# A change to a kernel

A Trainium2 kernel in raw Bass. Each change is traced through the code before it is run; then its result is given, and at the end why.

## The inputs

From the reference program:

~~~python
D_MODEL = 1024
BATCH = 1
SEQ = 1024
DEPTH = 2
N_META = 16
N_A_LAYERS = DEPTH // 2
N_B_LAYERS = DEPTH - N_A_LAYERS
POOL_WINDOWS = (2, 4, 8, 16)
N_POOL_GROUPS = len(POOL_WINDOWS)
POOL_GROUP_DIM = D_MODEL // N_POOL_GROUPS
HEAD_DIM = 64
N_Q_HEADS = D_MODEL // HEAD_DIM
N_KV_HEADS = max(1, N_Q_HEADS // 8)
GROUP = N_Q_HEADS // N_KV_HEADS
ATTN_DIM = N_Q_HEADS * HEAD_DIM
KV_DIM = N_KV_HEADS * HEAD_DIM
WINDOW = 128
BLOCK = 128
N_BUCKETS = 32
MAX_DISTANCE = 128
D_FF = (((8 * D_MODEL + 2) // 3 + 255) // 256) * 256
EPS = 1e-6
PAD_FRONT = (-N_META) % BLOCK
DEPTH_2 = 1
D_MIX = D_MODEL
D_A = D_MIX // 2
D_B = D_MIX - D_A
HEAD_A = 64
G_A = D_A // HEAD_A
HEAD_B = 64
H_B = D_B // HEAD_B
CHUNK = 128
DECAY_RANK = 64
ICLR_RANK = 64
LN_EPS = 1e-5
GN_EPS = 64e-5
ALPHA = (2 * DEPTH_2) ** 0.25
BETA = (8 * DEPTH_2) ** -0.25
N_COLS_A = 3 * D_A
N_COLS_B = 4 * D_B + DECAY_RANK + ICLR_RANK
N_COLS = N_COLS_A + N_COLS_B
_drawn_inputs = setup_inputs
def setup_inputs(seed=0):
    out = dict(first_inputs(seed))
    for name, value in second_inputs(seed + 1).items():
        if name != "x":
            out[name + "_2"] = value
    return out
def setup_inputs(seed=0):
    import zlib
    import numpy as np
    out = dict(_drawn_inputs(seed))
    spreads = {}
    factors = {'b_k': 24.984,
     'b_q': 3.522,
     'sinks': 8.0,
     'ln_v_g_2': 6.254,
     'ln_v_b_2': 28.554,
     'w_up_2': 4.854,
     'k_k_2': 25.876,
     'gn_g_2': 8.0,
     'gn_b_2': 42.921,
     'ln_b_2': 2.858,
     'b_spatial_2': 3.606}
    for name, (base, spread) in spreads.items():
        noise = np.random.default_rng([zlib.crc32(name.encode()), seed]).standard_normal(out[name].shape)
        drawn = base * np.exp(spread * noise) if base else spread * noise
        out[name] = __import__('jax').numpy.asarray(drawn.astype(out[name].dtype))
    for name, factor in factors.items():
        out[name] = (out[name] * factor).astype(out[name].dtype)
    return out
~~~

## The kernel

This version passes the check below. Parts that the changes do not touch are left out, as marked.

~~~python
import concourse.bass as bass
from concourse import mybir
from contextlib import ExitStack, contextmanager
from itertools import count, groupby
f32 = mybir.dt.float32
f32r = mybir.dt.float32r
ALU = mybir.AluOpType
ACT = mybir.ActivationFunctionType
P = 128
D = 1024
KC = D // P
SEQ = 1024
# ... lines 13 to 182 left out
def pool_stage(b, fetch, residual, store, post_gain, pre_gain, bias):
    nc, ins = b.nc, b.ins
    G = len(POOLS)
    N = len(TILES_META)
    BANDS = C_MBAND - C_BAND
    XS = 6
    with b.stage() as ctx:
# ... lines 190 to 193 left out
        xn = b.sb(ctx, "xn", [P, 2, D])
        gpost = b.sb(ctx, "gpost", [P, D])
        gpre = b.sb(ctx, "gpre", [P, D])
        scale = b.sb(ctx, "pool_scale_rows", [P, D])
# ... lines 198 to 206 left out
        tp = b.ps(ctx, "pool_tp", [P, KC, P])
# ... lines 208 to 229 left out
        with nc.Block() as block:
            @block.sync
            def _(sp):
# ... lines 233 to 237 left out
                def keep(t):
                    sp.wait_ge(s["x"], t + 1)
                    sp.dma_start(store[cols(t), :], b.Y[0:rows(t), t]).then_inc(s["stored"], 16)
# ... lines 241 to 245 left out
                sp.dma_start(scale[:, :], rows_of(ins["pool_scale"][0])).then_inc(s["weights"], 16)
                load(2)
                sp.dma_start(gpost[:, :], rows_of(post_gain)).then_inc(s["gains"], 16)
                load(3)
                sp.dma_start(gpre[:, :], rows_of(pre_gain)).then_inc(s["gains"], 16)
                sp.dma_start(b.ident[:, :], ins["cst"][:, C_ID:C_ID + P]).then_inc(s["gains"], 16)
# ... lines 252 to 260 left out
                sp.wait_ge(s["stored"], 16 * N)
# ... lines 262 to 275 left out
            def _(act):
                act.wait_ge(s["eps"], 1)
                def square(t, src, row, total, root):
# ... lines 279 to 281 left out
                    act.activation(st[0:r, row + 1, t:t + 1], st[0:r, row, t:t + 1], ACT.Sqrt, bias=b.eps[0:r], scale=1.0 / D).then_inc(s[root], 1)
# ... lines 283 to 287 left out
                for k in range(N + 5):
# ... lines 289 to 306 left out
                    if 0 <= t < N:
                        act.wait_ge(s["tp"], t + 1)
                        act.activation(placed(b.XH, t), gathered(turned(t), t), ACT.Copy).then_inc(s["xh"], 1)
# ... lines 310 to 312 left out
            def _(dve):
# ... lines 314 to 316 left out
                def low(t):
                    if 0 <= t < N:
                        dve.wait_ge(s["xh"], t + 1)
                        dve.tensor_tensor(placed(b.XL, t), gathered(turned(t), t), placed(b.XH, t).bitcast(f32), ALU.subtract).then_inc(s["xl"], 1)
                inverted(0)
                inverted(1)
                for k in range(N + 5):
# ... lines 324 to 326 left out
                    if 0 <= t < N:
                        r = rows(t)
                        dve.wait_ge(s["ss1"], t + 1)
                        dve.wait_ge(s["gains"], 48)
                        dve.tensor_tensor(b.Y[0:r, t], mx[0:r, t % 2], gpost[0:r], ALU.mult).then_inc(s["xg"], 1)
                        dve.wait_ge(s["sd1"], t + 1)
                        dve.reciprocal(st[0:r, 5, t:t + 1], st[0:r, 4, t:t + 1]).then_inc(s["r1"], 1)
                        dve.wait_ge(s["r1"], t + 1)
                        dve.wait_ge(s["xg"], t + 1)
                        dve.scalar_tensor_tensor(b.Y[0:r, t], b.Y[0:r, t], st[0:r, 5, t:t + 1], xin[0:r, t % XS], ALU.mult, ALU.add).then_inc(s["x"], 1)
                    t = k - 3
                    if 0 <= t < N:
                        r = rows(t)
                        dve.wait_ge(s["sd2"], t + 1)
                        dve.reciprocal(st[0:r, 8, t:t + 1], st[0:r, 7, t:t + 1]).then_inc(s["r2"], 1)
                        dve.wait_ge(s["r2"], t + 1)
                        if t >= 2:
                            dve.wait_ge(s["tp"], t - 1)
                        dve.scalar_tensor_tensor(xn[0:r, t % 2], b.Y[0:r, t], st[0:r, 8, t:t + 1], gpre[0:r], ALU.mult, ALU.mult).then_inc(s["xn"], 1)
# ... lines 346 to 350 left out
                    if k == 0:
                        dve.wait_ge(s["weights"], 48)
                        for c in range(2 * G):
                            dve.scalar_tensor_tensor(wraw[:, c], wraw[:, c], gmix[:, c:c + 1], scale[:, 256 * (c // 2):256 * (c // 2 + 1)], ALU.mult, ALU.mult).then_inc(s["wg"], 1)
# ... lines 355 to 362 left out
            def _(pe):
# ... lines 364 to 369 left out
                for k in range(N + 4):
# ... lines 371 to 391 left out
                    if 0 <= t < N:
                        r = rows(t)
                        if t == 0:
                            pe.wait_ge(s["gains"], 48)
                            bias.emptied(pe)
                        pe.wait_ge(s["xn"], t + 1)
                        if t == N - 3:
                            pe.wait_ge(s["pl"], N)
                        elif t > N - 3:
                            pe.wait_ge(s["xg"], t + 1)
                        elif t:
                            pe.wait_ge(s["xl"], t)
                        for f in range(KC):
                            last = pe.transpose(turned(t)[:, f, 0:r], xn[0:r, t % 2, f * P:(f + 1) * P], b.ident[0:r, 0:r])
                        last.then_inc(s["tp"], 1)
                    t = k - 1
                    if 0 <= t < N:
                        r = rows(t)
                        pe.wait_ge(s["pl"], t + 1)
                        if t >= 2:
                            pe.wait_ge(s["xg"], t - 1)
# ... lines 413 to 422 left out
class Tail:
    STEPS = 5
    def __init__(self, b, ctx, name, tiles, residual, store, post_gain, pre_gain=None, modulate=None, cols=None,
                 ready=None, junk=None, tp=None, sole=False, loads=2, slots=2, lag_2=2, lag_h=3, lag_l=None):
        self.b, self.tiles, self.residual, self.store = b, tiles, residual, store
        self.post_gain, self.pre_gain, self.modulate = post_gain, pre_gain, modulate
        self.loads, self.slots, self.N = loads, slots, len(tiles)
        self.lag_2, self.lag_h, self.lag_l = lag_2, lag_h, lag_l or slots + 2
        self.cols = cols or (lambda t: slice(tiles[t][0], tiles[t][0] + tiles[t][1]))
        self.ready = ready or (lambda eng, t: None)
        self.sole = sole
        self.rx = b.sb(ctx, name + "rx", [P, loads, D])
        self.junk = junk if junk is not None else b.sb(ctx, name + "junk", [P, D])
        self.xn = b.sb(ctx, name + "xn", [P, 2, D])
        self.gpost = b.sb(ctx, name + "gpost", [P, D])
        self.gpre = b.sb(ctx, name + "gpre", [P, D]) if pre_gain is not None else None
        self.scale = b.sb(ctx, name + "scale", [P, KC]) if modulate else None
        self.shift = b.sb(ctx, name + "shift", [P, KC]) if modulate else None
# ... lines 441 to 447 stand in the diff
        sp.dma_start(self.gpost[:, :], rows_of(self.post_gain)).then_inc(s, 16)
        self.gains = 16
        if self.gpre is not None:
            sp.dma_start(self.gpre[:, :], rows_of(self.pre_gain)).then_inc(s, 16)
            self.gains += 16
        if self.modulate:
            sp.dma_start(self.scale[:, :], self.modulate[0].rearrange("(k p) -> p k", p=P), allow_slow_non_contiguous=True).then_inc(s, 16)
            sp.dma_start(self.shift[:, :], self.modulate[1].rearrange("(k p) -> p k", p=P), allow_slow_non_contiguous=True).then_inc(s, 16)
            self.gains += 32
    def load(self, sp, t):
        r = self.tiles[t][1]
        if t >= self.loads:
            sp.wait_ge(self.s["x"], t - self.loads + 1)
        sp.dma_start(self.rx[0:r, t % self.loads], self.residual(t)).then_inc(self.s[f"rx{t % self.loads}"], 16)
    def keep(self, sp, t):
        c, r = self.tiles[t]
        sp.wait_ge(self.s["x"], t + 1)
        sp.dma_start(self.store[c:c + r, :], self.b.Y[0:r, t]).then_inc(self.s["stored"], 16)
    def sync(self, sp):
        ahead = self.loads - 1
# ... lines 468 to 473 left out
        sp.wait_ge(self.s["stored"], 16 * self.N)
    def gpsimd(self, pool):
        for t in range(0 if self.sole else self.N):
            s, r, Y = self.s, self.tiles[t][1], self.b.Y
            pool.wait_ge(s[f"rx{t % self.loads}"], 16 * (t // self.loads + 1))
            pool.wait_ge(s["xg"], t + 1)
            pool.tensor_tensor(Y[0:r, t], Y[0:r, t], self.rx[0:r, t % self.loads], ALU.add).then_inc(s["x"], 1)
    def _square(self, act, t, row, total, root):
# ... lines 482 to 484 left out
        act.activation(st[0:r, row + 1, t:t + 1], st[0:r, row, t:t + 1], ACT.Sqrt, bias=self.b.eps[0:r], scale=1.0 / D).then_inc(self.s[root], 1)
# ... lines 486 to 490 left out
    def scalar_first(self, act, t):
        if 0 <= t < self.N:
            self.ready(act, t)
            self._square(act, t, 0, "ss1", "sd1")
    def scalar_kept(self, act, t, i):
        s, st, half = self.s, self.st, slice(512, D)
        self.ready(act, t)
        act.activation(self.junk[:, half], self.b.Y[:, t, half], ACT.Square, accum_out=st[:, 6, t:t + 1]).then_inc(s["kept"], 1)
        act.wait_ge(s["kept"], i + 1)
        act.activation(st[:, 7, t:t + 1], st[:, 6, t:t + 1], ACT.Identity, bias=self.b.eps[:, :], scale=1.0 / D).then_inc(s["root"], 1)
    def scalar_late(self, act, t, bank, i):
        s, st = self.s, self.st
        act.activation(self.junk[:, 0:512], bank, ACT.Square, accum_out=st[:, 0, t:t + 1]).then_inc(s["ss1"], 1)
        act.wait_ge(s["ss1"], t + 1)
        act.wait_ge(s["root"], i + 1)
        act.activation(st[:, 1, t:t + 1], st[:, 0, t:t + 1], ACT.Sqrt, bias=st[:, 7, t:t + 1], scale=1.0 / D).then_inc(s["sd1"], 1)
    def vector_late(self, dve, t, bank, first):
        s, st, Y = self.s, self.st, self.b.Y
        dve.wait_ge(s["sd1"], t + 1)
        dve.reciprocal(st[:, 2, t:t + 1], st[:, 1, t:t + 1]).then_inc(s["r1"], 1)
        dve.wait_ge(s["r1"], t + 1)
        first(dve.scalar_tensor_tensor(Y[:, t, 0:512], bank, st[:, 2, t:t + 1], self.gpost[:, 0:512], ALU.mult, ALU.mult))
        dve.scalar_tensor_tensor(Y[:, t, 512:D], Y[:, t, 512:D], st[:, 2, t:t + 1], self.gpost[:, 512:D], ALU.mult, ALU.mult).then_inc(s["xg"], 1)
        dve.wait_ge(s[f"rx{t % self.loads}"], 16 * (t // self.loads + 1))
        dve.wait_ge(s["xg"], t + 1)
        dve.tensor_tensor(Y[:, t], Y[:, t], self.rx[:, t % self.loads], ALU.add).then_inc(s["x"], 1)
    def scalar_second(self, act, t):
        if 0 <= t < self.N and not self.modulate:
            act.wait_ge(self.s["x"], t + 1)
            self._square(act, t, 3, "ss2", "sd2")
    def scalar_scaled(self, act, t):
        s = self.s
        if 0 <= t < self.N and not self.modulate and self.gpre is None and not self.diagonal:
            r = self.tiles[t][1]
            act.wait_ge(s["r2"], t + 1)
            if t >= 2:
                act.wait_ge(s["tp"], t - 1)
            act.activation(self.xn[0:r, t % 2], self.b.Y[0:r, t], ACT.Copy, scale=self.st[0:r, 5, t:t + 1]).then_inc(s["xn"], 1)
    def scalar_high(self, act, t):
        s = self.s
        if 0 <= t < self.N:
            r = self.tiles[t][1]
            if self.modulate and t == 0:
                act.wait_ge(s["gains"], self.gains)
            if self.modulate and t >= 2:
                act.wait_ge(s["xl"], t - 1)
            for i, f in enumerate(self._halves(t)):
# ... lines 538 to 546 stand in the diff
            return self.xn[:, t % 2].rearrange("p (k t) -> p k t", t=P)[:, f]
        return self.tp[:, t % self.slots, f, 0:self.tiles[t][1]]
    def vector(self, dve, k):
        if self.sole:
            self.vector_low(dve, k - self.lag_l)
        self.vector_first(dve, k)
        if self.lag_2 == 1:
            self.vector_second(dve, k - 1)
        if not self.sole:
            self.vector_low(dve, k - self.lag_l)
        if self.lag_2 > 1:
            self.vector_second(dve, k - self.lag_2)
    def vector_first(self, dve, t):
        s, st, Y = self.s, self.st, self.b.Y
        if t == 0:
            dve.wait_ge(s["gains"], self.gains)
        if 0 <= t < self.N:
            r = self.tiles[t][1]
            self.ready(dve, t)
            dve.wait_ge(s["sd1"], t + 1)
            dve.reciprocal(st[0:r, 2, t:t + 1], st[0:r, 1, t:t + 1]).then_inc(s["r1"], 1)
            dve.wait_ge(s["r1"], t + 1)
            dve.scalar_tensor_tensor(Y[0:r, t], Y[0:r, t], st[0:r, 2, t:t + 1], self.gpost[0:r], ALU.mult, ALU.mult).then_inc(s["xg"], 1)
            if self.sole:
                dve.wait_ge(s[f"rx{t % self.loads}"], 16 * (t // self.loads + 1))
                dve.wait_ge(s["xg"], t + 1)
                dve.tensor_tensor(Y[0:r, t], Y[0:r, t], self.rx[0:r, t % self.loads], ALU.add).then_inc(s["x"], 1)
    def _halves(self, t):
        return [slice(0, KC)] if t + 1 < self.N else [slice(0, KC // 2), slice(KC // 2, KC)]
    def vector_low(self, dve, t):
        if 0 <= t < self.N:
            r, o = self.tiles[t][1], self.cols(t)
            for i, f in enumerate(self._halves(t)):
                dve.wait_ge(self.s["xh"], t + i + 1)
                dve.tensor_tensor(self.b.XL[:, f, o], self._turned(t, f), self.b.XH[:, f, o].bitcast(f32), ALU.subtract).then_inc(self.s["xl"], 1)
    def vector_second(self, dve, t):
        s, st, Y, xn = self.s, self.st, self.b.Y, self.xn
# ... lines 584 to 586 left out
        if not self.modulate:
            dve.wait_ge(s["sd2"], t + 1)
            dve.reciprocal(st[0:r, 5, t:t + 1], st[0:r, 4, t:t + 1]).then_inc(s["r2"], 1)
            if self.diagonal:
                dve.wait_ge(s["r2"], t + 1)
                if t >= 2:
                    dve.wait_ge(s["tp"], t - 1)
                dve.tensor_scalar(xn[0:r, t % 2, 0:r], self.b.ident[0:r, 0:r], st[0:r, 5, t:t + 1], None, ALU.mult).then_inc(s["xn"], 1)
            if self.gpre is not None:
                dve.wait_ge(s["r2"], t + 1)
# ... lines 597 to 602 stand in the diff
        s, r = self.s, self.tiles[t][1]
        src = self.b.Y[0:r, t] if self.modulate or self.diagonal else self.xn[0:r, t % 2]
# ... lines 605 to 611 stand in the diff
            for f in range(half.start, half.stop):
                if self.diagonal:
                    last = pe.matmul(self.tp[:, t % self.slots, f, 0:r], src[:, f * P:(f + 1) * P], self.xn[0:r, t % 2, 0:r], start=True, stop=True)
                else:
                    last = pe.transpose(self.tp[:, t % self.slots, f, 0:r], src[:, f * P:(f + 1) * P], self.b.ident[0:r, 0:r])
            last.then_inc(s["tp"], 1)
HALF_Q = NQ // 2
QUARTER = 4 * P
def strassen_ffn(b, fetch, name, layer, off, NS, make_tail, first_gain):
    nc, ins = b.nc, b.ins
    half = 512 + off // 2
    W = half // NS
    N = NQ - 2
# ... lines 625 to 632 left out
    FIRST_TILE = 1 if off else 0
    with b.stage() as ctx:
        ps = b.ps(ctx, name + "ps", [P, 8, 512])
        with ExitStack() as early:
# ... lines 637 to 645 left out
            md_odd = b.sb(early, name + "md", [P, D]) if off else None
            mt = b.sb(early, name + "mt", [P, 2, META]) if off else None
# ... lines 648 to 651 left out
        strips = b.sb(ctx, name + "strips", [P, 512]) if off else None
        Y = b.Y[:, :, :].rearrange("p t d -> p (t d)")
# ... lines 654 to 659 left out
        md = (Y[:, 15 * QUARTER:15 * QUARTER + D], md_odd[:, :]) if off else None
# ... lines 661 to 677 left out
        tp = ps[:, bank_b[0]:bank_b[0] + 4].rearrange("p (s c) (f t) -> p s (c f) t", s=2, t=P)
# ... lines 679 to 684 left out
        tail = make_tail(ctx, out_ready, tp)
# ... lines 686 to 715 left out
        AHEAD = 3
# ... lines 717 to 719 left out
        def loads(n):
# ... lines 721 to 782 left out
        LATE = range(FIRST_TILE + 4, FIRST_TILE + 8)
        kept_at = {P4_FIRST + 5 + i: i for i in range(4)}
        SPLIT_AT = P3_FIRST + 5
        with nc.Block() as block:
            @block.sync
            def _(sp):
# ... lines 789 to 927 left out
                sp.wait_ge(tail.s["stored"], 16 * tail.N)
# ... lines 929 to 946 left out
            def _(act):
# ... lines 948 to 1056 left out
                def keep_and_load(t):
                    tail.keep(act, t)
                    if t + tail.loads < tail.N:
                        tail.load(act, t + tail.loads)
# ... lines 1061 to 1065 left out
                done = {P1_FIRST + AHEAD: (P1_FIRST - 1, bank_b, 0, 0), P6_FIRST + AHEAD: (P6_FIRST - 1, bank_b, 1, 1), P3_FIRST + AHEAD: (P3_FIRST - 1, bank_a, 0, 1)}
                for n in range(BEFORE, len(steps)):
                    if n in done:
                        copies(*done[n])
                    if off and n == 7:
# ... lines 1071 to 1073 left out
                    if off and n == P1_FIRST + 2:
# ... lines 1075 to 1089 left out
                    if n in kept_at:
                        tail.scalar_kept(act, LATE[kept_at[n]], kept_at[n])
                    if n == SPLIT_AT + 1:
                        if first_gain:
                            act.wait_ge(s["first"], 1)
                        else:
                            act.wait_ge(b.s_first, 16 * b.fetched)
                        act.activation(b.first_high[:, :], b.first[:, :], ACT.Copy).then_inc(s["first"], 1)
                    step_high(n)
                for k in range(6):
                    if k < 4:
                        act.wait_ge(s["pd"], tile_done(LAST, k))
# ... lines 1102 to 1111 stand in the diff
            def _(dve):
                def classical_low():
                    for k in range(2):
                        f = slice(2 * P * k, 2 * P * (k + 1))
                        dve.wait_ge(s["chi"], k + 1)
                        dve.tensor_tensor(low[0][:, 0, f], b.first[:, f], high[0][:, 0, f].bitcast(f32), ALU.subtract).then_inc(s["clo"], 1)
                    for k in range(2):
                        f = slice(2 * P * k, 2 * P * (k + 1))
                        dve.wait_ge(s["chi"], k + 3)
                        dve.tensor_tensor(low[0][:, 6, f], raw[0][:, 6, f], high[0][:, 5, f].bitcast(f32), ALU.subtract).then_inc(s["clo"], 1)
# ... lines 1122 to 1128 left out
                def classical_hidden(q):
                    for i in range(2):
                        dve.wait_ge(s["g1"], 2 * q + i + 1)
                        dve.wait_ge(s["cls"], 4 * q + 3 + i)
                        if q:
                            dve.wait_ge(s_st[0][i], 16 * q)
                            if off:
# ... lines 1136 to 1139 left out
                def whole(out, k, i):
                    dve.tensor_tensor(out, quarter(b.XH, k, i).bitcast(f32), quarter(b.XL, k, i).bitcast(f32), ALU.add).then_inc(s["sv"], 1)
# ... lines 1142 to 1148 left out
                def made_sums(par, i, wait, a_at, b_at, c_at):
# ... lines 1150 to 1156 left out
                    dve.tensor_tensor(x[:, 2], x[:, 5], x[:, 0], ALU.add).then_inc(s["t"], 1)
# ... lines 1158 to 1171 left out
                def pair_sums(i, m):
                    dve.wait_ge(s["h"], 2 * i + 8)
                    dve.tensor_tensor(tm[:, 1, 0], tm[:, 0, 2], tm[:, 1, 2], ALU.add).then_inc(s["hs"], 1)
# ... lines 1175 to 1182 left out
                def body(i, par, m, wait=True, more=True, pair=True):
# ... lines 1184 to 1192 left out
                    dve.tensor_tensor(tm[:, par, 1], tm[:, par, 1], group(C_GROUP), ALU.add).then_inc(s["c"], 1)
# ... lines 1194 to 1200 left out
                    dve.tensor_tensor(tm[:, par, 2], tm[:, par, 2], group(a_group(par)), ALU.add).then_inc(s["c"], 1)
# ... lines 1202 to 1206 left out
                    dve.tensor_tensor(tm[:, par, 0], tm[:, par, 0], group(C_GROUP), ALU.add).then_inc(s["c"], 1)
# ... lines 1208 to 1267 left out
                def first_pair():
# ... lines 1269 to 1272 left out
                    dve.tensor_tensor(a21, a21, a22, ALU.add).then_inc(s["zs"], 1)
# ... lines 1274 to 1277 left out
                def add_out(first, banks, half_rows, feature, ev):
                    for t in range(4):
# ... lines 1280 to 1282 left out
                        dve.tensor_tensor(y, y, ps[:, banks[t]], ALU.add).then_inc(s["acc"], 1)
                def run():
                    done = {P5_FIRST + AHEAD: (P5_FIRST - 1, bank_a, 0, 0, 0), P7_FIRST + AHEAD: (P7_FIRST - 1, bank_b, 0, 1, 8), P4_FIRST + AHEAD: (P4_FIRST - 1, bank_a, 1, 1, 4)}
                    for n in range(3, len(steps)):
# ... lines 1287 to 1292 left out
                        if n in done:
                            add_out(*done[n])
# ... lines 1295 to 1307 left out
                        if n in low_at:
                            tail.vector_low(dve, low_at[n])
# ... lines 1310 to 1313 left out
                            dve.wait_ge(s["first"], 2 if first_gain else 1)
                            dve.tensor_tensor(b.first_low[:, :], b.first[:, :], b.first_high[:, :].bitcast(f32), ALU.subtract).then_inc(s["first"], 1)
                        if n + 1 < len(steps):
                            step_sums(n + 1)
                        step_low(n)
                    for n in sorted(low_at):
                        if n >= len(steps):
                            tail.vector_low(dve, low_at[n])
                    for k in range(6):
                        if k < 4:
# ... lines 1324 to 1331 stand in the diff
                run()
            @block.tensor
            def _(pe):
                def matmul3(o, wh, wl, xh, xl, first, last):
                    pe.matmul(o, wh, xh, start=first, stop=False, skip_group_check=True)
                    pe.matmul(o, wh, xl, start=False, stop=False, skip_group_check=True)
                    return pe.matmul(o, wl, xh, start=False, stop=last, skip_group_check=True)
                def classical_part(q, upper, i, ks):
                    for k in ks:
# ... lines 1341 to 1362 left out
                def classical_second():
# ... lines 1364 to 1368 left out
                    if off:
# ... lines 1370 to 1383 left out
                def product(p, par, g, fresh):
                    xh, xl = operand(p)
                    for n in range(NS):
                        t = slice(W * n, W * (n + 1))
                        for k in range(4):
                            f = slice(P * k, P * (k + 1))
                            last = matmul3(ps[:, NS * g + n, 0:W], high[par][:, p, f], low[par][:, RAW[p], f], xh[:, k, t], xl[:, k, t], fresh and k == 0, k == 3)
# ... lines 1391 to 1435 left out
                def emptied(p, t):
                    if p == "P2" and off and t >= 2:
                        pe.wait_ge(s["c"], 3 * N)
                    if p == "P1":
                        pe.wait_ge(s["c"], 3 * N)
                        pe.wait_ge(s["g2"], N)
                        if off:
# ... lines 1443 to 1456 left out
                for n in range(LAST):
# ... lines 1458 to 1470 left out
                    if n in (BOTH, BOTH + 1):
                        continue
# ... lines 1473 to 1477 left out
                    if off and n == 1:
                        meta_pair(N // 2 - 1)
                    if off and n == 7:
                        pe.wait_ge(s["strips"], 4)
                        for y in range(2):
                            if y:
                                pe.wait_ge(s["msum"], 2)
                            for x in range(2):
                                at = slice(32 * x + 64 * y, 32 * x + 64 * y + META)
                                pe.matmul(ps[0:META, bank_a[x]], b.ident[at, at], strips[at], start=(y == 0), stop=(y == 1)).then_inc(s["msum"], 1)
                for t in range(4):
                    for n in range(LAST, len(steps)):
                        if t == 0:
# ... lines 1491 to 1497 stand in the diff
        pass
    def gpsimd(self, pool):
        pass
    def scalar(self, act):
        pass
    def scalar_step(self, act, m):
        pass
    def vector(self, dve, m):
        pass
    def tensor(self, pe, m):
        pass
PIECES = KC // 2
def project_features(b, fetch, name, chunks, small, evac_act, evac_dve=None, raws=3, guests=(), banks=4, within=False, ready_split=False):
    M = len(chunks)
    units = [(m, n, c0, w) for m in range(M) for n, (c0, w) in enumerate(chunks[m][1])]
# ... lines 1513 to 1515 left out
    for m, (_, _, gain) in enumerate(chunks):
# ... lines 1517 to 1523 left out
    with b.stage(within) as ctx:
# ... lines 1525 to 1528 left out
        s = {n: b.sem(ctx, name + n) for n in ("r0", "r1", "r2", "small", "gained", "hi", "lo", "unit", "act", "dve")}
# ... lines 1530 to 1539 left out
        with b.nc.Block() as block:
# ... lines 1541 to 1633 left out
            def _(pe):
                done = s["dve"] if evac_dve else s["act"]
                for m in range(M):
# ... lines 1637 to 1640 left out
                    for us in ([of[0]] if m == 0 else [[u] for u in of[m]]):
                        for k in range(KC):
# ... lines 1643 to 1647 left out
                            for u in us:
                                _, n, c0, w = units[u]
                                if u >= banks and k == 0:
                                    pe.wait_ge(done, u - banks + 1)
                                o = pr[:, u % banks, 0:w]
                                xh, xl = b.XH[:, k, c0:c0 + w], b.XL[:, k, c0:c0 + w]
# ... lines 1654 to 1660 left out
def project_tokens(b, fetch, name, weights, parts, small, evac, on_act=False, slots=2, raws=3, make_tail=None, order=None, side=None, ready_split=False):
# ... lines 1662 to 1664 left out
    with b.stage() as ctx:
# ... lines 1666 to 1669 left out
        s = {n: b.sem(ctx, name + n) for n in ("r0", "r1", "r2", "k1", "small", "hi", "lo", "left", "unit", "out")}
        src = weights.rearrange("(k p) f -> p k f", p=P)
        tail = make_tail(ctx, lambda eng, t: eng.wait_ge(s["out"], (parts - 1) * NT + t + 1)) if make_tail else None
# ... lines 1673 to 1675 left out
        with b.nc.Block() as block:
# ... lines 1677 to 1702 left out
            def _(act):
                def split(c, first=0, end=NP):
                    for i in range(c * NP + first, c * NP + end):
# ... lines 1706 to 1715 left out
                        if c >= slots:
                            if k + 2 < KC:
                                act.wait_ge(s["left"], (NP - 1) * (c - slots) + k // 2 + 1)
                            else:
                                act.wait_ge(s["unit"], NT * (c - slots + 1))
                        act.activation(wH[:, c % slots, k:k + 2], raw[:, i % raws], ACT.Copy).then_inc(s["hi"], 1)
# ... lines 1722 to 1742 left out
            def _(dve):
                def split(c, first=0, end=NP):
                    for i in range(c * NP + first, c * NP + end):
# ... lines 1746 to 1752 left out
                        dve.tensor_tensor(wL[:, c % slots, k:k + 2], raw[:, i % raws], wH[:, c % slots, k:k + 2].bitcast(f32), ALU.subtract).then_inc(s["lo"], 1)
# ... lines 1754 to 1777 left out
            def _(pe):
                def product(c, t, k):
# ... lines 1780 to 1783 left out
                    xh, xl = (x[:, k, P * t:P * (t + 1)] for x in (b.XH, b.XL))
# ... lines 1785 to 1841 left out
    def tensor(self, pe):
        pe.wait_ge(self.s_in, 32)
        pe.wait_ge(self.s_neg, 1)
        pe.matmul(self.pb, self.rel[:, :], self.hot[:, :], start=True, stop=True).then_inc(self.s_g, 1)
# ... lines 1846 to 1866 left out
class AdaGuest(Guest):
    def __init__(self, b, ctx, rows, end):
        self.b, self.rows, self.end = b, rows, end
        Y = b.Y[:, :, :].rearrange("p t d -> p (t d)")
# ... lines 1871 to 1899 left out
    def vector(self, dve, m):
        s = self.s
        if 1 <= m <= KC:
# ... lines 1903 to 1909 left out
            dve.scalar_tensor_tensor(self.acc, self.w[k % 2], self.cs[:, k:k + 1], self.acc, ALU.mult, ALU.add).then_inc(s["sum"], 1)
        if m == self.end:
            for c in range(6):
                dve.wait_ge(s["mm"], c + 1)
                dve.tensor_scalar(self.w[0][0:1, 512 * c:512 * (c + 1)], self.pm[:, c % 2], 1.0 if c // 2 == 1 else 0.0, None, ALU.add).then_inc(s["row"], 1)
    def tensor(self, pe, m):
        s = self.s
        if m == self.end:
            pe.wait_ge(s["zero"], 2)
            pe.wait_ge(s["sum"], KC)
            for c in range(6):
                if c >= 2:
                    pe.wait_ge(s["row"], c - 1)
                pe.matmul(self.pm[:, c % 2], self.ones[:, :], self.acc[:, 512 * c:512 * (c + 1)], start=True, stop=True).then_inc(s["mm"], 1)
# ... lines 1924 to 1946 left out
    def tensor(self, pe, m):
        if m == 4:
            pe.wait_ge(self.kv, self.keys + 3)
            pe.wait_ge(self.s["zero"], 3)
        if 4 <= m < 7:
            if m > 4:
                pe.wait_ge(self.s["moved"], m - 4)
            for i in range(3):
                t = 3 * (m - 4) + i
                last = pe.transpose(self.tv[:, i], self.VT[:, P * t:P * (t + 1)], self.b.ident[:, :])
            last.then_inc(self.s["turned"], 1)
# ... lines 1958 to 1961 left out
def attention_stage(b, KT, V, QT, bias_rows, sinks):
# ... lines 1963 to 1965 left out
    with b.stage() as ctx:
# ... lines 1967 to 1972 left out
        tp = b.ps(ctx, "attn_tp", [P, 2, 4, P])
        op = b.ps(ctx, "op", [P, 2, 512])
        s = {n: b.sem(ctx, "attn_" + n) for n in ("qk", "max", "less", "exp", "rd", "pn", "tp", "pT", "pv", "xh", "xl", "mask")}
# ... lines 1976 to 1980 left out
        with nc.Block() as block:
            @block.tensor
            def _(pe):
                for k in range(LAST):
# ... lines 1985 to 1995 left out
                    if 3 <= k < U + 3:
# ... lines 1997 to 2003 left out
                        last.then_inc(s["tp"], 1)
                    if 4 <= k < U + 4:
# ... lines 2006 to 2008 left out
                        if u >= 2:
                            pe.wait_ge(s["xl"], u - 1)
# ... lines 2011 to 2016 left out
            def _(dve):
# ... lines 2018 to 2020 left out
                for k in range(LAST):
                    if k < U:
# ... lines 2023 to 2031 left out
                        for e in range(2):
                            h = 2 * p + e
                            dve.tensor_tensor_reduce(out=lg[:, p, e, 0:2 * P], in0=qk[:, k % 2, e, 0:2 * P], in1=bias_rows[:, h], scale=-1.0, scalar=less[:, h:h + 1],
                                                     op0=ALU.add, op1=ALU.min, accum_out=nm[:, i, e:e + 1]).then_inc(s["max"], 1)
# ... lines 2036 to 2042 left out
                    if k >= 5:
                        u = k - 5
                        n, p, _ = unit(u)
                        dve.wait_ge(s["xh"], u + 1)
                        o = (slice(None), p, slice(P * n, P * (n + 1)))
                        dve.tensor_tensor(b.XL[o], op[:, u % 2, 0:P], b.XH[o].bitcast(f32), ALU.subtract).then_inc(s["xl"], 1)
# ... lines 2049 to 2056 left out
            def _(act):
                for k in range(1, LAST):
                    if k < U + 1:
# ... lines 2060 to 2063 left out
                        if u >= 4:
                            act.wait_ge(s["tp"], u - 3)
                            act.wait_ge(s["rd"], u - 3)
                        for e in range(2):
                            act.wait_ge(s["max"], 2 * u + e + 1)
                            act.activation(pr[:, i, e], lg[:, u % NP, e], ACT.Exp, bias=nm[:, i, e:e + 1], scale=-1.0, accum_out=den[:, i, e:e + 1]).then_inc(s["exp"], 1)
                    if 3 <= k < U + 3:
                        u = k - 3
                        act.wait_ge(s["tp"], u + 1)
                        if u >= 2:
                            act.wait_ge(s["pv"], u - 1)
                        act.activation(pT[:, u % 2], tp[:, u % 2], ACT.Copy).then_inc(s["pT"], 1)
                    if 4 <= k < U + 4:
# ... lines 2077 to 2079 left out
                        act.activation(b.XH[:, p, P * n:P * (n + 1)], op[:, u % 2, 0:P], ACT.Copy).then_inc(s["xh"], 1)
def fetch_gate(b, sp, layer):
    b.fetch_first(sp, b.ins["w_gate_up"][layer][0][:, 0:4])
def layer1_mixer(b, residual_out, x1, ada_rows, bias_table):
    ins = b.ins
    with b.stage() as ctx:
# ... lines 2086 to 2090 left out
        with b.stage() as c2:
# ... lines 2092 to 2107 left out
            def evac(act, m, n, c0, w, bank, _, u):
# ... lines 2109 to 2118 left out
                if m == 2 and n == 0:
                    act.activation(bq8[:, :], bq[:, :], ACT.Copy, scale=HD ** -0.5).then_inc(s_bq, 1)
# ... lines 2121 to 2133 left out
class SpatialGate:
# ... lines 2135 to 2160 left out
    def scalar(self, act, c):
        if c == 1:
            act.wait_ge(self.s["eps"], 1)
            act.wait_ge(self.s["chain"], 4)
            act.activation(self.st[:, 3], self.st[:, 2], ACT.Sqrt, bias=self.eps[:, :], scale=1.0 / HD).then_inc(self.s["sd"], 1)
# ... lines 2166 to 2195 left out
    def tensor(self, pe, t):
        s = self.s
        if t == self.FIRST:
            pe.wait_ge(s["mask"], 1)
            pe.wait_ge(s["vn"], 1)
        for g in self.HALF.get(t, ()):
            if g >= 4:
                pe.wait_ge(s["o"], g - 3)
            pe.matmul(self.vm[:, g % 4], self.ws[:, g], self.V[:, :, HD * g:HD * (g + 1)], start=True, stop=True).then_inc(s["mm"], 1)
# ... lines 2205 to 2373 left out
    def tensor(self, pe, m):
        s, gp = self.s, self.gp
        if 2 <= m < 6:
            c = m - 2
            pe.wait_ge(s["in"], 176)
            pe.wait_ge(s["th"], 1)
            if c:
                pe.wait_ge(s["rate"], 2 * c)
                pe.wait_ge(s["added"], 2 * c)
            for h in range(2):
                t = 2 * c + h
                pe.matmul(gp[:, 2 * h], self.low[0:HD, P * t:P * (t + 1)], self.up[0:HD], start=True, stop=True)
                mm = pe.matmul(gp[:, 2 * h + 1], self.up[HD:P, P * c:P * (c + 1)], self.low[HD:P, 512 * h:512 * (h + 1)], start=True, stop=True)
            mm.then_inc(s["pair"], 1)
        if 4 <= m < 8:
            c = m - 4
            pe.wait_ge(s["sq"], c + 1)
            if c:
                pe.wait_ge(s["sd"], c)
            for j in range(4):
                mm = pe.matmul(gp[32 * j:32 * (j + 1), 4, 0:256], self.ind[:, :], self.sq[c % 2][:, 256 * j:256 * (j + 1)], start=True, stop=True)
            mm.then_inc(s["ind"], 1)
        if 6 <= m < 10:
            c = m - 6
            pe.wait_ge(s["rn"], c + 1)
            if c:
                pe.wait_ge(s["kk"], c)
            else:
                pe.wait_ge(s["rate"], 8)
                pe.wait_ge(s["added"], 8)
            for j in range(4):
                x = slice(32 * j, 32 * j + 2)
                mm = pe.matmul(gp[:, j, 0:256], self.back[x], self.rn[c % 2][x], start=True, stop=True)
            mm.then_inc(s["back"], 1)
        if 10 <= m < 14:
            c = m - 10
            pe.wait_ge(s["rk"], c + 1)
            pe.wait_ge(s["kk"], 4)
            if c >= 2:
                pe.wait_ge(s["bv"], 2 * (c - 1))
            for h in range(2):
                mm = pe.matmul(gp[:, 2 * (c % 2) + h], self.blk[:, :], self.staged[c % 2][:, 512 * h:512 * (h + 1)], start=True, stop=True)
            mm.then_inc(s["sum"], 1)
# ... lines 2417 to 2456 left out
def recurrence_stage(b, PB, kk, ab, lw, tris, later):
# ... lines 2458 to 2462 left out
    with b.stage() as ctx:
# ... lines 2464 to 2479 left out
        S = b.sb(ctx, "S", [P, 4, H])
# ... lines 2481 to 2532 left out
        with nc.Block() as block:
# ... lines 2534 to 2565 left out
            def _(act):
# ... lines 2567 to 2602 left out
                def kept(t):
# ... lines 2604 to 3010 left out
def join_stage(b, PB, a):
    nc = b.nc
    gate = PB[:, 12:16]
    with b.stage() as ctx:
        tp = b.ps(ctx, "join_tp", [P, 2, 4, P])
# ... lines 3016 to 3049 left out
        self.rx = b.sb(ctx, "fin_x", [P, self.XS, 512])
# ... lines 3051 to 3063 left out
        s, N = self.s, len(self.pieces)
# ... lines 3065 to 3115 left out
            dve.scalar_tensor_tensor(sd[:, 2, k:k + 1], self.mv[:, k, 0:1], -1.0, sd[:, 1, k:k + 1], ALU.mult, ALU.mult).then_inc(s["shift"], 1)
    def tensor(self, pe, t):
        pass
# ... lines 3119 to 3147 left out
def program(nc, ins, out):
    with ExitStack() as ctx:
# ... lines 3150 to 3152 left out
        with ExitStack() as first, ExitStack() as early:
# ... lines 3154 to 3168 left out
            ada_rows = nc.dram_tensor("ada_rows", [1, 3 * D], f32, kind="Internal").ap()
            layer1_mixer(b, b.res[1], b.res[2], ada_rows, bias_table)
            x3, x4 = b.res[2], b.res[3]
            shift, scale1 = (ada_rows[0, D * i:D * (i + 1)] for i in range(2))
# ... lines 3173 to 3185 left out
~~~

## The check

Each version is built for the chip and then run in the instruction-level simulator with its race detector on. The run must end, and the outputs must be finite and agree with the reference within bounds. A version can fail by a data race, a semaphore race, a deadlock, NaN or inf, wrong values, a read of memory that it has not written, or a refusal by the build. The simulator fills memory that was never written with NaN and refuses most reads of bytes that still belong to an earlier tile.

## Change 1, to the kernel above

~~~diff
--- before.py
+++ after.py
@@ -441,7 +441,7 @@
         self.st = b.sb(ctx, name + "st", [P, 8, 9])
         self.diagonal = sole and modulate is None and pre_gain is None
         self.tp = tp if tp is not None else b.ps(ctx, name + "tp", [P, slots, KC, P])
-        names = [f"rx{i}" for i in range(loads)] + ["gains", "ss1", "sd1", "r1", "xg", "x", "ss2", "sd2", "r2", "xn", "tp", "xf", "xh", "xl", "stored", "kept", "root"]
+        names = [f"rx{i}" for i in range(loads)] + ["gains", "ss1", "sd1", "r1", "xg", "x", "ss2", "sd2", "r2", "xn", "tp", "xf", "xh", "xl", "stored", "kept", "root", "xd"]
         self.s = {n: b.sem(ctx, name + n) for n in names}
     def load_gains(self, sp):
         s = self.s["gains"]
@@ -538,9 +538,14 @@
                 act.wait_ge(s["tp"], t + i + 1)
                 if self.modulate:
                     for k in range(f.start, f.stop):
+                        if t >= self.N - 4 and k % 4 == 3:
+                            continue
                         act.activation(self.xn[:, t % 2, P * k:P * (k + 1)], self.tp[:, t % self.slots, k, 0:r], ACT.Identity,
                                        bias=self.shift[:, k:k + 1], scale=self.scale[:, k:k + 1]).then_inc(s["xf"], 1)
-                    act.wait_ge(s["xf"], KC * t + f.stop)
+                    late = max(0, t - (self.N - 4))
+                    act.wait_ge(s["xf"], KC * t + f.stop - 2 * late - (f.stop // 4 if t >= self.N - 4 else 0))
+                    if t >= self.N - 4:
+                        act.wait_ge(s["xd"], 2 * late + f.stop // 4)
                 act.activation(self.b.XH[:, f, self.cols(t)], self._turned(t, f), ACT.Copy).then_inc(s["xh"], 1)
     def _turned(self, t, f):
         if self.modulate:
@@ -597,6 +602,16 @@
                 if t >= 2:
                     dve.wait_ge(s["tp"], t - 1)
                 dve.scalar_tensor_tensor(xn[0:r, t % 2], Y[0:r, t], st[0:r, 5, t:t + 1], self.gpre[0:r], ALU.mult, ALU.mult).then_inc(s["xn"], 1)
+    def vector_scaled(self, dve, t):
+        s = self.s
+        if t >= 2:
+            dve.wait_ge(s["xl"], t - 1)
+        for i, f in enumerate(self._halves(t)):
+            dve.wait_ge(s["tp"], t + i + 1)
+            for k in range(f.start, f.stop):
+                if k % 4 == 3:
+                    dve.tensor_scalar(self.xn[:, t % 2, P * k:P * (k + 1)], self.tp[:, t % self.slots, k], self.scale[:, k:k + 1], self.shift[:, k:k + 1],
+                                      ALU.mult, ALU.add).then_inc(s["xd"], 1)
     def half(self, dve, c, t, out):
         pass
     def tensor(self, pe, t):
@@ -605,7 +620,11 @@
         pe.wait_ge(s["x" if self.modulate else "xn"], t + 1)
         if t >= self.slots:
             if self.modulate:
-                pe.wait_ge(s["xf"], KC * (t - self.slots + 1))
+                done = t - self.slots + 1
+                late = max(0, done - (self.N - 4))
+                pe.wait_ge(s["xf"], KC * done - 2 * late)
+                if late:
+                    pe.wait_ge(s["xd"], 2 * late)
             else:
                 pe.wait_ge(s["xl"], t - self.slots + 1)
         for half in self._halves(t):
@@ -1102,10 +1121,9 @@
                         tail.scalar_late(act, LATE[k], ps[:, bank_a[k]], k)
                     if 1 <= k < 5:
                         tail.scalar_second(act, LATE[k - 1])
-                    if off == 0 and 1 <= k < 5:
-                        tail.scalar_high(act, LATE[k - 1])
-                    if 1 <= k < 5:
                         keep_and_load(LATE[k - 1])
+                    if off == 0 and k >= 2:
+                        tail.scalar_high(act, LATE[k - 2])
                     if off and k >= 2:
                         tail.scalar_high(act, LATE[k - 2])
             @block.vector
@@ -1324,8 +1342,10 @@
                             tail.vector_late(dve, LATE[k], ps[:, bank_a[k]], lambda made: made.then_inc(s["last"], 1))
                         if 1 <= k < 5:
                             tail.vector_second(dve, LATE[k - 1])
+                        if off == 0 and k >= 2:
+                            tail.vector_low(dve, LATE[k - 2])
                         if off == 0 and 1 <= k < 5:
-                            tail.vector_low(dve, LATE[k - 1])
+                            tail.vector_scaled(dve, LATE[k - 1])
                         if off and k >= 2:
                             tail.vector_low(dve, LATE[k - 2])
                 feed()
@@ -1491,7 +1511,9 @@
                             pe.wait_ge(s["l2"], split_at[n + 1])
                         mm = tile(n, t, bank_a[t], False, n == len(steps) - 1)
                     mm.then_inc(s["pd"], 1)
-                for t in LATE:
+                    if off == 0 and t == 2:
+                        tail.tensor(pe, LATE[0])
+                for t in LATE[1 if off == 0 else 0:]:
                     tail.tensor(pe, t)
 class Guest:
     def sync(self, sp, m):
~~~

### Trace

1. The diff, in order.
 - Names list: a new semaphore `xd` on every Tail.
 - `scalar_high`: with `modulate` and `t >= N - 4`, ACT skips k = 3 and 7. The `xf` target shrinks and an `xd` wait is added.
 - `vector_scaled`: DVE computes k = 3 and 7 from `tp` into `xn`, reading `scale` and `shift`.
 - `tensor`: the slot-reuse wait counts `xf` and `xd` separately.
 - ACT epilogue, `off == 0`: `scalar_high` moves from `LATE[k-1]` to `LATE[k-2]`, after `keep_and_load`.
 - DVE epilogue: `vector_low` moves to `LATE[k-2]`, followed by `vector_scaled(LATE[k-1])`.
 - PE: the transpose of `LATE[0]` moves between the t = 2 and t = 3 matmul groups.

2. Tile numbers. With `off == 0`, `FIRST_TILE` is 0 and `LATE` is 4..7. `SEQ` is 1024, so N = 8 and N - 4 = 4. The tiles that skip features are therefore the tiles that get `vector_scaled`. `program` forms `shift, scale1` once, after `layer1_mixer`. The remaining calls are left out, so the modulated tail is taken to be this one's.

3. Does `xf` agree? Tiles 0..3 give 8 each, 32 in all. Each later tile gives 6.
 - t = 4: target 40 - 0 - 2 = 38, real 38.
 - t = 5: 48 - 2 - 2 = 44, real 44.
 - t = 6: 56 - 4 - 2 = 50, real 50.
 - t = 7, first half: 60 - 6 - 1 = 53, real 50 + 3. Second half: 64 - 6 - 2 = 56, real 56.
 The `xd` targets are 2, 4, 6, then 7 and 8, against two increments per tile. All are exact; ACT alone raises `xf` and DVE alone raises `xd`.

4. Slot reuse on PE. The tail's `tp` has s = 2.
 - t = 4: done = 3, `xf` 24.
 - t = 5: done = 4, `xf` 32.
 - t = 6: done = 5, late = 1, `xf` 38 and `xd` 2, exactly tile 4's readers.
 - t = 7: done = 6, `xf` 44 and `xd` 4, exactly tile 5's readers.
 No transpose overwrites a bank still being read.

5. Can DVE overwrite `xn` while the tile two back is still used? `vector_scaled` waits `xl >= t - 1`. For t = 4 that is 3, low(2), which itself waited for `xh` of tile 2, so ACT's read is finished too. For t = 5, low(3); for t = 6, low(4), issued at k = 2 before scaled(6) at k = 3; for t = 7, low(5), issued at k = 3. ACT and DVE write disjoint 128-column blocks. ACT's XH copy waits for both `xf` and `xd`, and `vector_low` waits for `xh`. The `xn` handoff closes.

6. Deadlock, by queue.
 - DVE: late4; late5, scaled4; late6, low4, scaled5; late7, low5, scaled6; low6, scaled7; low7.
 - ACT: late4; late5, keep4; late6, keep5, high4; late7, keep6, high5; keep7, high6; high7.
 - PE: groups 0, 1, 2, T4, group 3, T5, T6, T7.
 T4 needs `x >= 5`, from DVE late4, which needs ACT late4 and group 0; group 3 is not involved. scaled4 needs T4. ACT high4 needs `xd` 2, from scaled4. DVE late6 needs ACT late6, placed before high4. low4 needs high4, whose `xd` is already met. scaled5 needs T5, which needs `x >= 6` from late5 and group 3, whose `pd` increment waits on no late tile but tile 4, through T4 ahead of it.
 T6 needs `x` 7, `xf` 38 and `xd` 2, all obtainable before scaled6. T7 needs high5 and scaled5. scaled7 waits `tp` 8 then 9, matching the two halves. high7 needs `xd` 7 and 8, both from scaled7, whose own wait is low5. No cycle.

7. DMA waits in the new ACT order. `keep(4)` needs `x` 5; `load(4 + loads)` needs the same tile's `x`. If the left-out call keeps the default of two buffers, rx6 is issued at ACT k = 1, before DVE late6 needs it, and rx7 at k = 2. Moving keep ahead of high only issues these earlier.

8. Does T4 before group 3 let something be overwritten? Formerly `tp >= 5` implied that all matmuls were complete. Now high4 and low4 may write XH and XL columns 512..639 while group 3 runs. The `product` lines read XH and XL, but those belong to gate and up work. The operands of `tile` and the `step_*` buffers are left out, so whether the last steps keep data in those columns cannot be read. No printed line shows that they do. The transpose target is bank_b, while group 3 accumulates in `bank_a[t]`.

9. Operands of `tensor_scalar`. The input is PSUM fp32, the output SBUF fp32, and the two `[P, 1]` scalars are both fp32 in SBUF. The Trainium skill's VectorE pages ask two pointer scalars to share a dtype, which holds, and its PSUM page allows one PSUM tensor input. MULT then ADD equals ACT's `scale * in + bias`. The values match up to rounding.

10. Are `scale` and `shift` present for DVE? `load_gains` counts them in `gains`, including the 32 for modulation. `vector_first(0)` waits for the whole count on DVE. Its call in this stage is left out, but `vector_late` reads `gpost` with no wait of its own and depends on the same wait. Nothing shown contradicts it.

11. Do two engines meet in one PSUM bank? k = 0..3 share a bank, and k = 4..7 share the next. ACT reads k = 0, 1, 2 and DVE reads k = 3 with only the common `tp` wait. The Trainium skill's PSUM page says ScalarE-read with VectorE-read in one bank and quadrant is a collision on silicon. No semaphore orders these reads: ACT waits `xd` only after its own reads, and DVE never waits `xf`. That is a real exposure.
 In time, the queues often separate them. At tile 7, DVE first does a 1024-column low6 after ACT's high6, while ACT's three 128-column reads are short. At tile 5, overlap is quite possible. The bytes are disjoint and both accesses are reads, so a detector of conflicting memory accesses has nothing to report. Whether the check counts read against read in one bank is not established by the code.

12. PE against readers: T7's second half writes its second bank while the first half is read from the other bank. T5 fills the slot-1 banks while tile 4 is read from slot 0. These are separate.

13. Weighing. Counts, handoffs and queue order all close, with exact `xf` and `xd` totals on every trip. The riskiest new access is DVE's `self.tp[:, t % self.slots, k]` beside ACT's reads in the same bank. Its data are protected by the `tp` wait before it and by `pe.wait_ge(s["xd"], 2 * late)` after it, though simultaneous reading is not prevented. The second risk is the hidden operands of group 3. The forecast is a pass, with a bank conflict as the main alternative.

Verdict before the run: it passes the check (chance of passing: 69 in 100).

### Result

The version failed with a data race.

~~~text
PsumBankConflict: PSUM bank conflict (core 0): Activation READ(f1ps) and the earlier DVE READ(f1ps) both use PSUM bank 4, partitions 0-31, and nothing orders them: the earlier instruction is DVE instruction #1618 and engine Activation is only synchronized with DVE instructions through #1617.
Prior Instruction I-12300 : DVE TensorScalarPtr wait:S[p3tp]>=5 out=[dt.float32@p3xn_set+384:[[2048, 128], [1, 128]]] in=[dt.float32@f1ps_set+2432:[[4096, 128], [1, 128]], dt.float32@p3scale_set+3:[[8, 128], [1, 1]], dt.float32@p3shift_set+3:[[8, 128], [1, 1]]] op0=AluOpType.mult reverse0=False op1=AluOpType.add reverse1=False apply_transpose=False is_tensor_scalar_addr=False is_scalar_tensor_tensor=False is_tensor_tensor_scan=False negate_second_output=False  update:S[p3xd]++1
Current Instruction I-11323 : ACT Activation wait:S[p3tp]>=5 out=[dt.float32@p3xn_set:[[2048, 128], [1, 128]]] in=[dt.float32@f1ps_set+2048:[[4096, 128], [1, 128]], dt.float32@p3shift_set:[[8, 128], [1, 1]], dt.float32@p3scale_set:[[8, 128], [1, 1]], 0] func=ActivationFunctionType.Identity  update:S[p3xf]++1
~~~

## Trying a fix

Step 11 found it: DVE's k = 3 read at `f1ps_set+2432` and ACT's k = 0 read at `f1ps_set+2048` share bank 4 behind only `p3tp` >= 5. `vector_scaled` must wait for ACT's three `xf` reads per bank; waiting on ACT instead would need split loops.

~~~diff
--- before.py
+++ after.py
@@ -611,4 +611,5 @@
             for k in range(f.start, f.stop):
                 if k % 4 == 3:
+                    dve.wait_ge(s["xf"], KC * t - 2 * (t - (self.N - 4)) + 3 * (k // 4 + 1))
                     dve.tensor_scalar(self.xn[:, t % 2, P * k:P * (k + 1)], self.tp[:, t % self.slots, k], self.scale[:, k:k + 1], self.shift[:, k:k + 1],
                                       ALU.mult, ALU.add).then_inc(s["xd"], 1)
~~~

The new targets are 35 and 38, 41 and 44, 47 and 50, 53 and 56, each reached by ACT's reads of that bank before its `xd` wait. The next ACT or PE access follows `xd`. Scaled4 now needs high4, whose late6, `x` 6 and keep5 precede it, so no cycle appears; later tiles repeat this. The main risk is a fault hidden until now, around T4 before group 3 and its unprinted operands. Chance of passing: 82 in 100.

The patched version passed the check.

The run bears out the wait on ACT's reads and shows no second fault; the patched version was not run on a chip. It cures the conflict and keeps the split, giving up DVE's overlap with ACT's reads of the same bank. "would need split loops" is false: a conditional wait inside ACT's `for k in range(f.start, f.stop):` would do. "behind only" omits the `xl` waits, which order neither read against the other.

## Why change 1 failed

The rule is the check's own, as its message states it: two engines using one PSUM bank and quadrant must be ordered, even when both only read. Before the change, ACT alone read the modulated tail's `tp`, all eight features of each tile, and DVE's `vector_low` took its input from `xn` in SBUF, so no second reader existed.

A chip could be harmed. The Trainium skill's PSUM page measured ScalarE-read with VectorE-read on one bank and quadrant raising `PSUM_COLLISION`, status 1004, mostly with wrong data, when the two streams overlapped. Whether tile 4's reads overlap in time there is not run.

The trace in hindsight. Step 11 went wrong. It located the shared bank and wrote "No semaphore orders these reads", then set this aside because "a detector of conflicting memory accesses has nothing to report". That assumed disjoint bytes and two reads are exempt. The PSUM page it had just cited says the opposite, reads against reads included.

Its appeal to likely spacing was also no answer: a wait, not spacing, orders engines. Step 13 is right that the `tp` and later PE waits guard the data from PE and that "simultaneous reading is not prevented"; its error is to forecast a pass with that gap left open. The counts of steps 3 and 4 and the queue orders of step 6 recount correctly.

The risk of step 8, early writes to XH and XL, is not reported by the check: the patched version passed with the transpose of `LATE[0]` still ahead of group 3. The operands of group 3 stand in left-out lines, so the printed code alone does not settle that risk.

To carry over. When a change shares the evacuation of a PSUM tile between ScalarE and VectorE, map every slice to its 2 KiB bank and its 32-partition quadrants. Find a wait, or a chain of waits, that orders the two engines' accesses for each bank and quadrant they share, even if both only read disjoint columns. The same holds for any two engines that use PSUM, and for writes as for reads.
